# A change to a kernel

A Trainium2 kernel in Tile. Each change is traced through the code before it is run; then its result is given, and at the end why.

## The inputs

From the reference program:

~~~python
D_MODEL = 1024
BATCH = 1
SEQ = 256
DEPTH = 1
N_MIXERS = 2
D_RNN = 1280
LRU_BLOCKS = 16
LRU_BLOCK_W = D_RNN // LRU_BLOCKS
CONV_W = 4
LRU_C = 8.0
N_HEADS = 16
N_KV_HEADS = 4
HEAD_DIM = 64
GROUP = N_HEADS // N_KV_HEADS
WINDOW = 128
ATT_BLOCK = WINDOW
Q_DIM = N_HEADS * HEAD_DIM
KV_DIM = N_KV_HEADS * HEAD_DIM
QKV_DIM = Q_DIM + 2 * KV_DIM
N_GROUPS = 4
EXPERTS_PER_GROUP = 8
N_EXPERTS = N_GROUPS * EXPERTS_PER_GROUP
TOP_K = 2
D_EXPERT = 512
MOE_BLOCK = 128
ALPHA = (2 * DEPTH) ** 0.25
BETA = (8 * DEPTH) ** -0.25
LN_EPS = 1e-5
N_REC_LAYERS = (DEPTH + N_MIXERS - 1) // N_MIXERS
N_ATT_LAYERS = DEPTH // N_MIXERS
DEPTH_2 = 2
ALPHA_2 = (2 * DEPTH_2) ** 0.25
BETA_2 = (8 * DEPTH_2) ** -0.25
N_A = (DEPTH_2 + 1) // 2
N_B = DEPTH_2 // 2
D_FF = 2816
ML_HEADS = 4
ML_DQK = D_MODEL // (2 * ML_HEADS)
ML_DV = D_MODEL // ML_HEADS
ML_QK = ML_HEADS * ML_DQK
ML_PROJ = 2 * ML_QK + 2 * D_MODEL + 4 * ML_HEADS
CHUNK = 64
N_Q_HEADS = D_MODEL // HEAD_DIM
BLOCK = 128
def setup_inputs(seed=0):
    out = dict(first_inputs(seed))
    for name, value in second_inputs(seed + 1).items():
        if name != "x":
            out[name + "_2"] = value
    return out
def setup_inputs(seed=0):
    import zlib
    import numpy as np
    out = dict(_drawn_inputs(seed))
    spreads = {}
    factors = {'rec_conv_b': 2.821,
     'rec_b_r': 34.006,
     'rec_b_i': 26.102,
     'moe_b_group': 4.853,
     'moe_b_expert': 4.93,
     'ml_norm_g_2': 26.488,
     'at_sink_2': 31.648}
    for name, (base, spread) in spreads.items():
        noise = np.random.default_rng([zlib.crc32(name.encode()), seed]).standard_normal(out[name].shape)
        drawn = base * np.exp(spread * noise) if base else spread * noise
        out[name] = __import__('jax').numpy.asarray(drawn.astype(out[name].dtype))
    for name, factor in factors.items():
        out[name] = (out[name] * factor).astype(out[name].dtype)
    return out
~~~

## The kernel

This version passes the check below. Parts that the changes do not touch are left out, as marked.

~~~python
import math
from contextlib import ExitStack
import numpy as np
import concourse.bass as bass
import concourse.tile as tile
from concourse import mybir
F32 = mybir.dt.float32
F16 = mybir.dt.float16
I32 = mybir.dt.int32
AF = mybir.ActivationFunctionType
OP = mybir.AluOpType
AX = mybir.AxisListType.X
P = 128
S = 256
D = 1024
KD = D // P
NT = S // P
# ... lines 18 to 22 left out
D_EXP = 512
# ... lines 24 to 29 left out
EPS = 1e-5
ALPHA1 = 2.0 ** 0.25
ALPHA2 = 4.0 ** 0.25
WIN = 128
BIG = 1e30
SW = 256.0
SX = 16.0
SH = 4.0
SY = 4.0
CE = 2048
GATE_PAIRS = [[kt for kt in range(CT)
               if any((kt * P) // BW <= n <= (kt * P + P - 1) // BW
                      for n in range((m * P) // BW, (m * P + P - 1) // BW + 1))]
              for m in range(CT)]
N_PAIRS = sum(len(x) for x in GATE_PAIRS)
GATE_M_PER_CHUNK = 5
GATE_COLS = max(sum(len(x) for x in GATE_PAIRS[m:m + GATE_M_PER_CHUNK])
                for m in range(0, CT, GATE_M_PER_CHUNK)) * P
class Stream:
    def __init__(self, nc, spool, hpool, ns, nh):
        self.nc, self.spool, self.hpool = nc, spool, hpool
        self.cap = {"s": ns, "h": nh}
        self.live = {"s": [], "h": []}
        self.chunks = []
        self.stage = {}
        self.pair = {}
        self.dma_at = 0
# ... lines 57 to 62 stand in the diff
    def _slot(self, pool, c, dtype):
        live = self.live[pool]
        while live and live[0][1]:
            live.pop(0)
        if len(live) >= self.cap[pool]:
            return None
        live.append([c, False])
        if pool == "s":
            return self.spool.tile([P, CE], F32, tag="w", name=f"ws{c}")
        if dtype == F32:
            return self.hpool.tile([P, CE], F32, tag="wp", name=f"wm{c}")
        return self.hpool.tile([P, 2, CE], F16, tag="wp", name=f"wp{c}")
    def _free(self, pool, c):
        for e in self.live[pool]:
            if e[0] == c:
                e[1] = True
    def loads(self):
        while self.dma_at < len(self.chunks):
            c = self.dma_at
# ... lines 82 to 93 stand in the diff
            return False
        ap, cols, kind, pool = self.chunks[c]
        if kind == "raw":
            self.prep_at += 1
            return True
        if c not in self.stage:
            self.loads()
            if c not in self.stage:
                return False
        t = self._slot("h", c, F16)
        if t is None:
            return False
        w = self.stage.pop(c)
        scale = kind
        h = cols // 2
        for a, b in ((0, h), (h, cols)):
            self.nc.scalar.activation(t[:, 0, a:b], w[:, a:b], AF.Copy, scale=scale)
            self.nc.vector.scalar_tensor_tensor(t[:, 1, a:b], w[:, a:b], scale, t[:, 0, a:b],
                                                op0=OP.mult, op1=OP.subtract)
        self.pair[c] = t
        self._free(pool, c)
        self.prep_at += 1
        return True
    def pump(self, n=1):
        self.loads()
        if not self.hold:
            for _ in range(n):
                if self.prep_at >= self.limit or not self.prep_one():
                    break
        self.loads()
    def get(self, c):
        while self.prep_at <= c:
            if not self.prep_one():
                raise RuntimeError(f"chunk {c} cannot be had")
        self.loads()
        if self.chunks[c][2] == "raw":
            return self.stage[c]
        return self.pair[c]
# ... lines 132 to 138 stand in the diff
class Build:
    def __init__(self, tc, ins, out, ns=7, nh=7, stages=None):
        self.tc, self.nc, self.i, self.out = tc, tc.nc, ins, out
        self.ns, self.nh = ns, nh
        self.stages = stages
    def mm3(self, ps, w, x, first, last, swap=False):
        mm = self.nc.tensor.matmul
        wh, wl = w
        xh, xl = x
        a = ((wh, xh), (wl, xh), (wh, xl))
        for n, (l, r) in enumerate(a):
            mm(ps, l, r, start=first and n == 0, stop=last and n == 2)
    def run(self):
        with ExitStack() as ctx:
            tc, nc = self.tc, self.nc
            ctx.enter_context(tc.manual_schedule())
            self.cp = ctx.enter_context(tc.tile_pool(name="cp", bufs=1))
            self.act = ctx.enter_context(tc.tile_pool(name="act", bufs=1))
            sp = ctx.enter_context(tc.tile_pool(name="sp", bufs=self.ns))
            hp = ctx.enter_context(tc.tile_pool(name="hp", bufs=self.nh))
            self.pj = ctx.enter_context(tc.tile_pool(name="pj", bufs=4, space=bass.MemoryType.PSUM))
            self.po = ctx.enter_context(tc.tile_pool(name="po", bufs=1, space=bass.MemoryType.PSUM))
            self.st = Stream(nc, sp, hp, self.ns, self.nh)
            self.plan()
            self.consts()
            self.body()
    def bank(self, name):
        return self.pj.tile([P, 512], F32, tag="pj", name=name)
    def plan(self):
        st, i = self.st, self.i
        self.c = {}
        def seq(key, ap, kind):
            self.c[key] = [st.add(ap[n], ap.shape[-1], kind) for n in range(ap.shape[0])]
        self.c["x"] = [st.add(i["xt"], CE, "raw")]
        w = i["rec_in"]
        seq("rec_in_r", w[0:CT // 2], SW)
        self.c["gates"] = [st.add(i["rec_gate"][n], GATE_COLS, "raw") for n in range(i["rec_gate"].shape[0])]
        seq("rec_in_g", w[CT // 2:], SW)
        seq("rec_out", i["rec_out"], SW)
# ... lines 178 to 187 stand in the diff
            seq(("ffn_in", f), i["ffn_in"][f], SW)
            seq(("ffn_out", f), i["ffn_out"][f], SW)
            if f == 0:
                seq("ml_g", i["ml_g"], SW)
                seq("ml_qk", i["ml_qk"], SW)
                seq("ml_vo", i["ml_vo"], SW)
                seq("ml_out", i["ml_out"], SW)
            if f == 2:
                seq("at_qkv", i["at_qkv"], SW)
                seq("at_out", i["at_out"], SW)
    def const_tile(self, shape, dtype, name):
        return self.cp.tile(shape, dtype, name=name)
    def consts(self):
        nc, i = self.nc, self.i
        self.st.loads()
        jp = self.const_tile([P, P], I32, "jp")
        nc.gpsimd.iota(jp, pattern=[[1, P]], base=0, channel_multiplier=-1)
        self.ident = self.const_tile([P, P], F32, "ident")
        nc.vector.tensor_scalar(self.ident, jp, 0.0, None, op0=OP.is_equal)
        self.jp = jp
        self.rp = self.const_tile([P, 9, CT], F32, "rp")
        nc.scalar.dma_start(self.rp, i["rec_par"])
        self.lnc = self.const_tile([P, 2, 8, KD], F32, "lnc")
        nc.scalar.dma_start(self.lnc, i["ln_col"])
        self.lns = self.const_tile([P, 2, 8, KD], F32, "lns")
        nc.vector.tensor_scalar(self.lns, self.lnc, SX, None, op0=OP.mult)
        self.mhalf = self.const_tile([P, 1], F32, "mhalf")
        nc.gpsimd.memset(self.mhalf, -0.5)
        self.gb = self.const_tile([64, 2], F32, "gb")
        nc.scalar.dma_start(self.gb, i["ml_gb"])
# ... lines 218 to 225 stand in the diff
        self.lnr = t
    def rstd(self, out, var, eps):
        nc = self.nc
        nc.gpsimd.tensor_scalar_add(out, var, eps)
# ... lines 230 to 236 stand in the diff
        return r, mv
    def ln_stats(self, n, tt, r, make):
        nc = self.nc
        stt = self.act.tile([P, 2, 6], F32, tag="bst", bufs=2, name=f"bst{n}_{tt}")
        mv = self.act.tile([P, 3], F32, tag="mv", bufs=2, name=f"mv{n}_{tt}")
        for m in make:
            m()
        for h in range(2):
            nc.vector.bn_stats(stt[:, h], r[:, h * 512:(h + 1) * 512])
        nc.vector.bn_aggr(mv[:, 0:2], stt)
        return mv
    def ln_z(self, z, r, mv, eps):
        self.rstd(mv[:, 2:3], mv[:, 1:2], eps)
        for h in range(2):
            s = slice(h * 512, (h + 1) * 512)
            self.nc.vector.tensor_scalar(z[:, s], r[:, s], mv[:, 0:1], mv[:, 2:3], op0=OP.subtract, op1=OP.mult)
        return z
    def ln_t(self, n, tt, z, split=True):
        nc = self.nc
        tab = self.lns if split else self.lnc
        xs = self.act.tile([P, KD, P], F32, tag="xs", bufs=2, name=f"xs{n}_{tt}")
        t0 = tt * P
        ps = [self.po.tile([P, 512], F32, tag=f"po{tt}{h}", name=f"lt{n}_{tt}{h}") for h in range(2)]
        for h in range(2):
            for k in range(4):
                kk = 4 * h + k
                nc.tensor.transpose(ps[h][:, k * P:(k + 1) * P], z[:, kk * P:(kk + 1) * P], self.ident)
        for h in range(2):
            for k in range(4):
                kk = 4 * h + k
                src, g, b = ps[h][:, k * P:(k + 1) * P], tab[:, 0, n, kk:kk + 1], tab[:, 1, n, kk:kk + 1]
                if k == 3:
                    nc.scalar.activation(xs[:, kk, :], src, AF.Identity, scale=g, bias=b)
                else:
                    nc.vector.tensor_scalar(xs[:, kk, :], src, g, b, op0=OP.mult, op1=OP.add)
            if split:
                ks = slice(4 * h, 4 * h + 4)
                nc.scalar.activation(self.xh[:, ks, t0:t0 + P], xs[:, ks, :], AF.Copy)
        if split:
            for h in range(2):
                ks = slice(4 * h, 4 * h + 4)
                nc.vector.tensor_tensor(self.xl[:, ks, t0:t0 + P], xs[:, ks, :], self.xh[:, ks, t0:t0 + P],
                                        op=OP.subtract)
        return xs
    def ln_x(self, tt, z):
        nc = self.nc
        nc.gpsimd.tensor_tensor(self.xa[:, tt], z, self.lnr[:, 0], op=OP.mult)
        nc.gpsimd.tensor_tensor(self.xa[:, tt], self.xa[:, tt], self.lnr[:, 1], op=OP.add)
    def ln_final(self, tt, r, mv, eps):
# ... lines 286 to 288 left out
        for s in sl:
            nc.vector.scalar_tensor_tensor(r[:, s], r[:, s], mv[:, 0:1], self.lnr[:, 0, s], op0=OP.subtract, op1=OP.mult)
        for n, s in enumerate(sl):
            nc.vector.scalar_tensor_tensor(r[:, s], r[:, s], mv[:, 2:3], self.lnr[:, 1, s], op0=OP.mult, op1=OP.add)
            (nc.sync, nc.scalar)[n].dma_start(self.out[tt * P:(tt + 1) * P, s], r[:, s])
    def x3(self, k, ts=slice(0, S)):
        return self.xh[:, k, ts], self.xl[:, k, ts]
    def wpair(self, t, a, b):
        return t[:, 0, a:b], t[:, 1, a:b]
    def out_proj(self, n, key, yh, yl, nk, scale, alpha, fill, split=True, final=False, order=None, hooks={}):
        nc, st = self.nc, self.st
        ids = self.c[key]
        lead = min(6, nk - 1)
        po = [[self.po.tile([P, 512], F32, tag=f"po{t}{h}", name=f"po{n}_{t}{h}") for h in range(2)] for t in range(2)]
        used = {}
        def step(t, k):
            c = ids[k // 2]
            w = st.get(c)
            o = (k % 2) * D
# ... lines 308 to 310 left out
            used[c] = used.get(c, 0) + 1
# ... lines 312 to 345 left out
        st.hold = False
# ... lines 347 to 352 left out
    def rglru(self):
        nc, st, i = self.nc, self.st, self.i
        with ExitStack() as ctx:
            wk = ctx.enter_context(self.tc.tile_pool(name="rg", bufs=2))
            xc = wk.tile([P, CT, S], F32, bufs=1, name="xc")
            aa = wk.tile([P, CT, S], F32, bufs=1, name="aa")
            vv = wk.tile([P, CT, S], F32, bufs=1, name="vv")
            mm_ = wk.tile([P, CT, S], F32, bufs=1, name="mm_")
            self.ln_rows(0)
            self.router_consts()
            cw, cb, br, bi, lam = 0, 4, 5, 6, 7
            xw = st.get(self.c["x"][0]).rearrange("p (k s) -> p k s", k=KD)
            for h in range(2):
                s = slice(4 * h, 4 * h + 4)
                nc.scalar.activation(self.xh[:, s], xw[:, s], AF.Copy, scale=SX)
                nc.vector.scalar_tensor_tensor(self.xl[:, s], xw[:, s], SX, self.xh[:, s], op0=OP.mult,
# ... lines 369 to 371 left out
            def proj(key, m, pump=True):
                c = self.c[key][m // 2]
                w = st.get(c)
                p = self.bank(f"pr{key}{m}")
                for k in range(KD):
                    a = ((m % 2) * KD + k) * P
                    self.mm3(p[:, :S], self.wpair(w, a, a + P), xp(k), k == 0, k == KD - 1)
# ... lines 379 to 383 left out
            st.get(self.c["rec_in_r"][0])
            rp = self.rp
            g = wk.tile([P, 6, CT], F32, bufs=1, name="rgp")
# ... lines 387 to 394 left out
            xrp = [wk.tile([P, S + 4], F32, bufs=1, name=f"xrp{n}") for n in range(3)]
# ... lines 396 to 399 left out
            def gate(m):
                c = self.c["gates"][m // GATE_M_PER_CHUNK]
                w = st.get(c)
                n0 = sum(len(GATE_PAIRS[q]) for q in range(m - m % GATE_M_PER_CHUNK, m))
                p = self.bank(f"pg{m}")
                for gi in range(2):
                    cc = self.c["gates"][gi * 2 + m // GATE_M_PER_CHUNK]
                    w = st.get(cc)
# ... lines 408 to 445 left out
            yb = {}
            def mix(m):
                nc.vector.tensor_tensor(vv[:, m], vv[:, m], mm_[:, m], op=OP.mult)
                nc.vector.tensor_tensor_scan(vv[:, m], aa[:, m], vv[:, m], 0.0, op0=OP.mult, op1=OP.add)
                yb[m] = wk.tile([P, S], F32, name=f"yy{m}", tag="ti")
                nc.vector.scalar_tensor_tensor(yb[m], vv[:, m], 0.5 * SY, gl[m], op0=OP.mult, op1=OP.mult)
                nc.scalar.activation(yh[:, m], yb[m], AF.Copy)
            def low(m):
                nc.vector.tensor_tensor(yl[:, m], yb[m], yh[:, m], op=OP.subtract)
# ... lines 455 to 457 left out
            yy = mm_.bitcast(F16)
# ... lines 459 to 469 left out
            self.xs = {}
            def fill(tt, part, xs):
                self.xs[tt] = xs
                if part == 1:
                    return
                for k in range(KD):
                    nc.tensor.matmul(self.logits[:, tt * 36:tt * 36 + 36], xs[:, k], self.wr[:, k], start=k == 0,
                                     stop=k == KD - 1)
            self.wr = self.act.tile([P, KD, 36], F32, name="wr")
            nc.scalar.dma_start(self.wr, i["moe_r"])
            self.out_proj(0, "rec_out", yh, yl, CT, SY * SW, ALPHA1, fill, split=False)
    def softplus(self, pool, z, shape, name):
        nc = self.nc
        t = [pool.tile(shape, F32, bufs=1, name=f"{name}{n}") for n in range(4)]
# ... lines 484 to 488 left out
        V = nc.vector
        V.scalar_tensor_tensor(t[0], z, -1.0, z, op0=OP.mult, op1=OP.max)
        nc.scalar.activation(t[0], t[0], AF.Exp, scale=-1.0)
        V.tensor_scalar(t[1], t[0], 2.0, None, op0=OP.add)
        V.reciprocal(t[1], t[1])
        V.tensor_tensor(t[0], t[0], t[1], op=OP.mult)
        V.tensor_tensor(t[1], t[0], t[0], op=OP.mult)
# ... lines 496 to 498 left out
        V.scalar_tensor_tensor(t[2], t[2], 2.0, t[0], op0=OP.add, op1=OP.mult)
    def router_consts(self):
        nc = self.nc
        V = nc.vector
        T = lambda shape, name: self.cp.tile(shape, F32, name=name)
# ... lines 504 to 508 left out
        V.tensor_scalar(self.j32, self.jf, float(CAP), None, op0=OP.mult)
# ... lines 510 to 512 left out
        V.tensor_scalar(self.tri, self.jp, 0.0, None, op0=OP.is_gt)
# ... lines 514 to 517 left out
    def router(self, wk):
        nc = self.nc
        T = lambda shape, name: wk.tile(shape, F32, bufs=1, name=name)
        V = nc.vector
# ... lines 522 to 552 left out
        V.tensor_tensor(ge, G, gm.to_broadcast([P, NT, 4]), op=OP.subtract)
# ... lines 554 to 562 left out
        V.scalar_tensor_tensor(sl, ov, 1e6, sl, op0=OP.mult, op1=OP.add)
        slot = T([P, NT, 2], "slot")
# ... lines 565 to 567 left out
                V.scalar_tensor_tensor(tmp[:, 2 * n + t], M[:, n, t], 1.0, sl[:, t], op0=OP.mult, op1=OP.mult,
                                       accum_out=slot[:, t, n:n + 1])
        def gates():
            gg = T([P, NT, 1], "gg")
            V.tensor_reduce(gg, ge, axis=AX, op=OP.add)
            V.reciprocal(gg, gg)
            V.tensor_scalar(gt[:, :, 0:1], gt[:, :, 1:2], 1.0, None, op0=OP.add)
            V.reciprocal(gt[:, :, 0:1], gt[:, :, 0:1])
            V.tensor_tensor(gt[:, :, 0:1], gt[:, :, 0:1], gg, op=OP.mult)
            V.tensor_tensor(gt[:, :, 1:2], gt[:, :, 1:2], gt[:, :, 0:1], op=OP.mult)
        def spill():
            gov, gov2, cnt = T([P, NT, 32], "gov"), T([P, NT, 32], "gov2"), T([P, 1], "cnt")
            for n, d in enumerate((gov, gov2)):
                V.tensor_tensor(d, M[:, n], ov, op=OP.mult)
            V.tensor_tensor(ov, gov, gov2, op=OP.add)
            V.tensor_reduce(cnt, ov, axis=mybir.AxisListType.XY, op=OP.add)
            for n, d in enumerate((gov, gov2)):
                V.tensor_tensor(d, d, gt[:, :, n:n + 1].to_broadcast([P, NT, 32]), op=OP.mult)
            V.tensor_tensor(gov, gov, gov2, op=OP.add)
            pf = self.bank("flag")
            nc.tensor.matmul(pf[:, 0:1], ones, cnt, start=True, stop=True)
            flag = wk.tile([P, 1], I32, bufs=1, name="flag")
            V.tensor_copy(flag, pf[:, 0:1])
            return gov, flag
        return slot, gt, gates, spill
    def moe(self, fill):
        nc, st, i = self.nc, self.st, self.i
# ... lines 595 to 608 stand in the diff
                og = wk.tile([P, NT, P], F32, name=f"og{q}", tag="og")
                t2 = wk.tile([P, NT, P], F32, name=f"ot{q}", tag="ot")
                for t in range(NT):
                    V.tensor_scalar(og[:, t], jq, sq[:, q, t, 0:1], None, op0=OP.is_equal)
                    V.tensor_scalar(t2[:, t], jq, sq[:, q, t, 1:2], None, op0=OP.is_equal)
                V.tensor_tensor(oh, og, t2, op=OP.add)
                xg = wk.tile([P, KD, P], F32, name=f"xg{q}", tag="xg")
                for h in range(2):
                    p = self.bank(f"xg{q}_{h}")
                    for k in range(4):
                        kk = 4 * h + k
                        for t in range(NT):
                            nc.tensor.matmul(p[:, k * P:(k + 1) * P], self.xa[:, t, kk * P:(kk + 1) * P], oh[:, t],
                                             start=t == 0, stop=t == NT - 1)
                    V.tensor_copy(xg[:, 4 * h:4 * h + 4], p.rearrange("p (k s) -> p k s", k=4))
                if q == 0:
                    gates()
                for t in range(NT):
                    V.tensor_scalar(og[:, t], og[:, t], gt[:, t, 0:1], None, op0=OP.mult)
                    V.scalar_tensor_tensor(og[:, t], t2[:, t], gt[:, t, 1:2], og[:, t], op0=OP.mult, op1=OP.add)
                p = self.bank(f"st{q}")
                for t in range(NT):
                    nc.tensor.transpose(p[:, t * P:(t + 1) * P], og[:, t], self.ident)
                sT = wk.tile([P, S], F32, name=f"sT{q}", tag="sT")
                nc.scalar.activation(sT, p[:, :S], AF.Copy)
                return xg, sT
            def quad_in(q, xg):
                hp = {}
                for m in ("w1", "w3"):
                    hp[m] = self.bank(f"h{m}{q}")
                for h in range(2):
                    for m in ("w1", "w3"):
                        ws = [st.get(self.c["moe"][q, m, h, e]) for e in range(4)]
                        for k in range(4):
                            for e in range(4):
                                r = slice(e * CAP, (e + 1) * CAP)
                                nc.tensor.matmul(hp[m][r, :], xg[:, 4 * h + k, r], ws[e][:, k * 512:(k + 1) * 512],
                                                 start=h == 0 and k == 0, stop=h == 1 and k == 3)
# ... lines 647 to 653 stand in the diff
            def quad_t(q, hd):
# ... lines 655 to 661 stand in the diff
                yp = [self.po.tile([P, 512], F32, tag=f"po0{n}", name=f"yp{q}_{n}") for n in range(2)]
                for h in range(2):
                    ws = [st.get(self.c["moe"][q, "w2", h, e]) for e in range(4)]
                    for k in range(2):
                        for n in range(2):
                            for e in range(4):
                                r = slice(e * CAP, (e + 1) * CAP)
                                nc.tensor.matmul(yp[n][r, :], hT[:, 2 * h + k, r],
                                                 ws[e][:, k * D + n * 512:k * D + n * 512 + 512],
                                                 start=h == 0 and k == 0, stop=h == 1 and k == 1)
# ... lines 672 to 678 stand in the diff
            def combine(q, y, sT):
                last = q == nq - 1
                for t in range(NT):
                    for n in range(2):
                        c = self.po.tile([P, 512], F32, tag=f"po1{n}", name=f"cb{q}_{t}{n}")
                        s = slice(n * 512, (n + 1) * 512)
                        nc.tensor.matmul(c, sT[:, t * P:(t + 1) * P], y[:, s], start=True, stop=True)
                        V.tensor_tensor(acc[:, t, s], acc[:, t, s], c, op=OP.add)
            nxt = select(0)
            prev = None
# ... lines 689 to 698 stand in the diff
                    combine(*prev)
                hT = quad_t(q, hd)
# ... lines 701 to 708 stand in the diff
            st.prep_one()
            self.ln_t(1, 0, zs[0])
            self.ln_x(0, zs[0])
            st.prep_one()
            fill(0, 0, None)
            mv = self.ln_stats(1, 1, acc[:, 1], [])
            self.ln_z(zs[1], acc[:, 1], mv, EPS)
            st.prep_one()
            self.ln_t(1, 1, zs[1])
            self.ln_x(1, zs[1])
            st.prep_one()
            st.hold = False
# ... lines 721 to 735 stand in the diff
                    ps = self.bank(f"ovp{f}")
                    for n_, m in enumerate(("w1", "w3")):
                        for h in range(2):
                            src = flat[m][:, h, :].rearrange("p (k c) -> p k c", k=4)[:, :, f * P:(f + 1) * P]
                            nc.sync.dma_start(wb[h].rearrange("p (k c) -> p k c", k=4), src)
                        for t in range(NT):
                            for k in range(KD):
                                nc.tensor.matmul(ps[:, n_ * S + t * P:n_ * S + (t + 1) * P],
                                                 wb[k // 4][:, (k % 4) * P:(k % 4 + 1) * P], self.xs[t][:, k],
                                                 start=k == 0, stop=k == KD - 1)
                    nc.scalar.activation(sg, ps[:, :S], AF.Silu)
                    V.tensor_tensor(hT[:, f], sg, ps[:, S:], op=OP.mult)
                for nn in range(2):
                    ps = [self.bank(f"ovo{nn}{t}") for t in range(NT)]
                    for f in range(4):
                        nc.sync.dma_start(wb[f % 2], flat["w2"][:, f // 2, (f % 2) * D + nn * 512:(f % 2) * D + nn * 512 + 512])
                        for t in range(NT):
                            nc.tensor.matmul(ps[t], hT[:, f, t * P:(t + 1) * P], wb[f % 2], start=f == 0, stop=f == 3)
                    for t in range(NT):
                        s = slice(nn * 512, nn * 512 + 512)
                        V.scalar_tensor_tensor(acc[:, t, s], ps[t], gov[:, t, 0:1], acc[:, t, s], op0=OP.mult, op1=OP.add)
                V.tensor_copy(g2[:, :, 0:N_EXP - 1], gov[:, :, 1:N_EXP])
                V.tensor_copy(gov[:, :, 0:N_EXP - 1], g2[:, :, 0:N_EXP - 1])
    def ffn_fill(self, f):
        st = self.st
        self.__dict__.setdefault("jb", {})
        def fill(tt, part, xs):
            for j in range(2 * part, 2 * part + 2):
                w = st.get(self.c["ffn_in", f][j])
                if tt == 0:
                    self.jb[f, j] = self.bank(f"j{f}_{j}")
                for a in range(2):
                    self.ffn_mm(self.jb[f, j], w, a, slice(tt * P, (tt + 1) * P))
                if tt == 1:
# ... lines 770 to 773 left out
    def ffn_mm(self, p, w, a, ts):
        for k in range(KD):
            o = (k * 2 + a) * P
            self.mm3(p[:, a * S + ts.start:a * S + ts.stop], self.wpair(w, o, o + P), self.x3(k, ts), k == 0,
                     k == KD - 1)
    def ffn(self, f, n, nfill, final=False):
        nc, st = self.nc, self.st
        with ExitStack() as ctx:
            wk = ctx.enter_context(self.tc.tile_pool(name=f"ff{f}", bufs=3))
            self.ln_rows(n)
            hh = wk.tile([P, NF, S], F16, bufs=1, name=f"hh{f}")
            hl = wk.tile([P, NF, S], F16, bufs=1, name=f"hl{f}")
            inv = 1.0 / (SX * SW)
            hv = {}
            def evac(j, p):
                sg = wk.tile([P, S], F32, name=f"sg{f}_{j}", tag="sg")
                nc.scalar.activation(sg, p[:, :S], AF.Silu, scale=inv)
                hv[j] = wk.tile([P, S], F32, name=f"hv{f}_{j}", tag="hv")
                nc.vector.scalar_tensor_tensor(hv[j], p[:, S:], SH * inv, sg, op0=OP.mult, op1=OP.mult)
# ... lines 793 to 797 left out
            for j in range(NF):
# ... lines 799 to 802 left out
                w = st.get(c)
                p = self.bank(f"j{f}_{j}")
# ... lines 805 to 811 left out
    def ml_fill(self):
        st = self.st
        self.mb = {}
        def fill(tt, part, xs):
            ts = slice(tt * P, (tt + 1) * P)
            if tt == 0:
                for n in (0, 1) if part == 0 else (2, 3):
                    self.mb[n] = self.bank(f"mb{n}")
            if part == 0:
                c = self.c["ml_g"][0]
                w = st.get(c)
                for a in range(2):
                    for k in range(KD):
                        o = (k * 2 + a) * 64
                        self.mm3(self.mb[0][0:64, a * S + tt * P:a * S + (tt + 1) * P], self.wpair(w, o, o + 64),
                                 self.x3(k, ts), k == 0, k == KD - 1)
                if tt == 1:
                    st.done(c)
                    self.ml_gates()
            for m in (0, 1) if part == 0 else (2, 3, 4, 5):
                self.qk_mm(self.mb[1 + m // 2], m, ts, "ml_qk", tt == 1)
        return fill
    def ml_gates(self):
        V = self.nc.vector
# ... lines 836 to 841 left out
        self.st.hold = True
    def qk_mm(self, p, m, ts, key, last):
        st = self.st
        c = self.c[key][m // 2]
        w = st.get(c)
        b = (m % 2) * S
        for k in range(KD):
            o = ((m % 2) * KD + k) * P
            self.mm3(p[:, b + ts.start:b + ts.stop], self.wpair(w, o, o + P), self.x3(k, ts), k == 0, k == KD - 1)
# ... lines 851 to 853 left out
    def mlstm(self, n, nfill):
        nc, st, i = self.nc, self.st, self.i
        V = nc.vector
        inv = 1.0 / (SX * SW)
        with ExitStack() as ctx:
            wk = ctx.enter_context(self.tc.tile_pool(name="ml", bufs=2))
            self.ln_rows(n)
            one = lambda shape, name, dtype=F32: wk.tile(shape, dtype, bufs=1, name=name)
            ng = one([P, D], "ng")
            nc.gpsimd.dma_start(ng, i["ml_ng"].to_broadcast([P, D]))
            yh = one([P, KD, S], "myh", F16)
            yl = one([P, KD, S], "myl", F16)
# ... lines 866 to 881 left out
            ks = inv * (D // (2 * H)) ** -0.5
# ... lines 883 to 897 left out
            def tok_proj(h, j):
                c = self.c["ml_vo"][2 * h + j]
                w = st.get(c)
                p = self.bank(f"vo{h}{j}")
                for t in range(NT):
                    for k in range(KD):
                        self.mm3(p[:, t * DV:(t + 1) * DV], self.x3(k, slice(t * P, (t + 1) * P)),
                                 self.wpair(w, k * DV, (k + 1) * DV), k == 0, k == KD - 1)
# ... lines 906 to 916 left out
            def emit_w(h):
# ... lines 918 to 938 left out
                for d in range(2):
                    for t in range(NT):
                        V.tensor_tensor(w[:, d, t], w[:, d, t], ps[:, t * S + t * P:t * S + t * P + P], op=OP.mult)
                    s, tt = (0, 1) if d == 0 else (1, 0)
                    V.tensor_tensor(w[:, d, 2], w[:, d, 2], ps[:, s * S + tt * P:s * S + tt * P + P], op=OP.mult)
# ... lines 944 to 1021 left out
            self.out_proj(n, "ml_out", yh, yl, KD, SY * SW, ALPHA2, nfill, order=order,
                          hooks={4: lambda: emit_y(H - 2, hn2), 8: lambda: emit_y(H - 1, hn)})
    def at_fill(self):
        self.ab = {}
        def fill(tt, part, xs):
            ts = slice(tt * P, (tt + 1) * P)
            for m in range(4 * part, 4 * part + 4):
                if tt == 0 and m % 2 == 0:
                    self.ab[m // 2] = self.bank(f"ab{m}")
                self.qk_mm(self.ab[m // 2], m, ts, "at_qkv", tt == 1)
        return fill
    def attention(self, n, nfill):
        nc, st, i = self.nc, self.st, self.i
        V = nc.vector
        inv = 1.0 / (SX * SW)
        NPR = NQ // 2
        with ExitStack() as ctx:
            wk = ctx.enter_context(self.tc.tile_pool(name="at", bufs=2))
            self.ln_rows(n)
            one = lambda shape, name, dtype=F32: wk.tile(shape, dtype, bufs=1, name=name)
# ... lines 1042 to 1045 left out
            oh = one([P, KD, S], "aoh", F16)
            ol = one([P, KD, S], "aol", F16)
# ... lines 1048 to 1052 left out
            V.tensor_scalar(nv, nd, -(WIN + 0.5), -1e33, op0=OP.is_lt, op1=OP.mult)
            V.tensor_tensor(nd, nd, nv, op=OP.add)
            def evac_qk(dst, p, scale):
                nc.scalar.activation(dst, p.rearrange("p (h s) -> p h s", h=2), AF.Copy, scale=scale)
            qs = inv * HD ** -0.5
            evac_qk(kT, self.ab[0], inv)
            for m2 in range(3):
                evac_qk(qT[:, 2 * m2:2 * m2 + 2], self.ab[m2 + 1], qs)
            def q_proj(m2):
                p = self.bank(f"aq{m2}")
                for m in range(2 * m2 + 2, 2 * m2 + 4):
                    self.qk_mm(p, m, slice(0, S), "at_qkv", True)
                evac_qk(qT[:, 2 * m2:2 * m2 + 2], p, qs)
            def v_proj():
                c = self.c["at_qkv"][5]
                w = st.get(c)
                p = self.bank("av")
                for t in range(NT):
                    for k in range(KD):
                        self.mm3(p[:, t * S:(t + 1) * S], self.x3(k, slice(t * P, (t + 1) * P)),
                                 self.wpair(w, k * S, (k + 1) * S), k == 0, k == KD - 1)
                st.done(c)
                st.pump(2)
                nc.scalar.activation(vv, p.rearrange("p (t d) -> p t d", t=NT), AF.Copy, scale=inv)
            def heads(pr):
                kt, x = divmod(pr, 4)
                return 8 * kt + x, 8 * kt + 4 + x
# ... lines 1080 to 1086 stand in the diff
                for a, hd in enumerate(heads(pr)):
                    nc.gpsimd.tensor_scalar(bt[:, a], nd, 2.0 ** (-8.0 * (hd + 1) / NQ), None, op0=OP.mult)
                ps = {}
                for a in range(2):
                    ps[a] = self.po.tile([P, 512], F32, tag=f"po{pr % 2}{a}", name=f"asc{pr}{a}")
                for t in range(NT):
                    for a in range(2):
                        r = slice(a * HD, (a + 1) * HD)
                        nc.tensor.matmul(ps[a][:, t * S:(t + 1) * S], qT[r, pr, t * P:(t + 1) * P], kT[r, kt],
                                         start=True, stop=True)
                for t in range(NT):
                    for a in range(2):
                        V.tensor_tensor_reduce(e[:, t, a], ps[a][:, t * S:(t + 1) * S],
                                               bt[:, a, (1 - t) * P:(1 - t) * P + S], 1.0, -3e38, op0=OP.add,
                                               op1=OP.max, accum_out=sm[:, 0, 2 * t + a:2 * t + a + 1])
                V.tensor_tensor(sm[:, 0], sm[:, 0], sk[:, pr], op=OP.max)
                V.tensor_tensor(sm[:, 2], sk[:, pr], sm[:, 0], op=OP.subtract)
                V.tensor_scalar(sm[:, 1], sm[:, 0], -1.0, None, op0=OP.mult)
                nc.scalar.activation(sm[:, 3], sm[:, 2], AF.Exp)
                for t in range(NT):
                    for a in range(2):
                        c = 2 * t + a
                        nc.scalar.activation(e[:, t, a], e[:, t, a], AF.Exp, bias=sm[:, 1, c:c + 1],
                                             accum_out=sm[:, 4, c:c + 1])
                E_[pr], R_[pr] = e, sm
            DG = {}
            def diag(pr):
# ... lines 1114 to 1120 left out
            def turn(pr):
                e, dg = E_.pop(pr), DG.pop(pr)
                for a in range(2):
# ... lines 1124 to 1128 left out
                    x = wk.tile([P, NT, S], F32, name=f"apT{pr}{a}", tag="apT", bufs=4)
# ... lines 1130 to 1175 left out
            self.out_proj(n, "at_out", oh, ol, KD, SY * SW, ALPHA2, nfill,
                          hooks={0: lambda: tail(0), 2: lambda: tail(1), 5: lambda: tail(2)})
    def body(self):
        self.rglru()
        self.moe(self.ffn_fill(0))
# ... lines 1181 to 1186 left out
def tiles(w, cols=P):
# ... lines 1188 to 1197 left out
def layout(x, rec_w_in, rec_conv_w, rec_conv_b, rec_w_r, rec_b_r, rec_w_i, rec_b_i, rec_lambda, rec_w_out,
# ... lines 1199 to 1204 left out
    o["xt"] = x.T.reshape(KD, P, S).transpose(1, 0, 2).reshape(P, KD * S)
    o["x_tok"] = x.reshape(NT, P, D).transpose(1, 0, 2)
# ... lines 1207 to 1226 left out
    o["moe_r"] = np.concatenate([np.asarray(moe_w_group)[0], np.asarray(moe_w_expert)[0]], 1).reshape(
        KD, P, 36).transpose(1, 0, 2)
    o["moe_rb"] = np.concatenate([np.asarray(moe_b_group)[0], np.asarray(moe_b_expert)[0]])[None]
    for n, w in (("w1", moe_w1), ("w3", moe_w3)):
        o["moe_" + n] = np.asarray(w)[0].reshape(N_EXP, 2, 4, P, D_EXP).transpose(0, 1, 3, 2, 4).reshape(
            N_EXP, 2, P, CE)
    o["moe_w2"] = np.asarray(moe_w2)[0].reshape(N_EXP, 2, 2, P, D).transpose(0, 1, 3, 2, 4).reshape(N_EXP, 2, P, CE)
    g = np.concatenate([np.asarray(ln_g)[0], np.asarray(ln_g_2).reshape(6, D)])
    b = np.concatenate([np.asarray(ln_b)[0], np.asarray(ln_b_2).reshape(6, D)])
    gb = np.stack([g, b])
    o["ln_col"] = gb.reshape(2, 8, KD, P).transpose(3, 0, 1, 2)
    o["ln_row"] = gb.transpose(1, 0, 2)
    wi = np.asarray(ffn_w_in_2).reshape(4, KD, P, 2, NF, P)
    o["ffn_in"] = wi.transpose(0, 4, 2, 1, 3, 5).reshape(4, NF, P, CE)
    o["ffn_out"] = np.stack([rows2(w) for w in np.asarray(ffn_w_out_2).reshape(4, D_FF, D)])
    w = np.asarray(ml_w_in_2)[0]
    nqk = D // 2
    o["ml_qk"] = pack2(tiles(w[:, :2 * nqk]))
    v, og = tiles(w[:, 2 * nqk:2 * nqk + D], DV), tiles(w[:, 2 * nqk + D:2 * nqk + 2 * D], DV)
    o["ml_vo"] = np.stack([v, og], 1).reshape(2 * H, P, CE)
    wg = w[:, 2 * nqk + 2 * D:].reshape(KD, P, 4, H)
    gw = np.zeros((P, KD, 2, 64), f)
# ... lines 1249 to 1254 left out
    o["ml_g"] = gw.reshape(1, P, KD * 2 * 64)
# ... lines 1256 to 1259 left out
    order = [hd for pr in range(NQ // 2) for hd in (8 * (pr // 4) + pr % 4, 8 * (pr // 4) + 4 + pr % 4)]
    wq = w[:, :D].reshape(D, NQ, HD)[:, order].reshape(D, D)
    wk, wv = w[:, D:D + S], w[:, D + S:]
    qkv = np.concatenate([pack2(tiles(wk)), pack2(tiles(wq)), tiles(wv, S).reshape(1, P, CE)])
    o["at_qkv"] = qkv
    o["at_out"] = rows2(np.asarray(at_w_out_2)[0].reshape(NQ, HD, D)[order].reshape(D, D))
# ... lines 1266 to 1268 left out
def kernel(**inputs):
# ... lines 1270 to 1275 left out
    out = nc.dram_tensor("out_0_dram", (S, D), F32, kind="ExternalOutput").ap()
# ... lines 1277 to 1279 left out
    return r.results[0]["out_0_dram"].reshape(1, S, D)
~~~

## The check

Each version is built for the chip and then run in the instruction-level simulator with its race detector on. The run must end, and the outputs must be finite and agree with the reference within bounds. A version can fail by a data race, a semaphore race, a deadlock, NaN or inf, wrong values, a read of memory that it has not written, or a refusal by the build. The simulator fills memory that was never written with NaN and refuses most reads of bytes that still belong to an earlier tile. Tile gives a tile its slot at its first write; tiles of one tag take their slots in the order in which the code first writes them, while other ready work may be reordered; a deadlock over slots is found when the kernel is built.

## Change 1, to the kernel above

~~~diff
--- before.py
+++ after.py
@@ -57,6 +57,7 @@
         self.prep_at = 0
         self.hold = False
         self.limit = 0
+        self.given = {}
     def add(self, ap, cols, kind, pool="s"):
         self.chunks.append((ap, cols, kind, pool))
         return len(self.chunks) - 1
@@ -82,12 +83,15 @@
             ap, cols, kind, pool = self.chunks[c]
             if pool == "h" and any(x[2] != "raw" for x in self.chunks[self.prep_at:c]):
                 return
-            t = self._slot(pool, c, F32)
+            t = self.given.get(pool) if pool not in self.cap else self._slot(pool, c, F32)
             if t is None:
                 return
             self.stage[c] = t
             self.nc.sync.dma_start(t[:, :cols], ap)
             self.dma_at += 1
+    def give(self, name, ap):
+        self.given[name] = ap
+        self.loads()
     def prep_one(self):
         c = self.prep_at
         if c >= len(self.chunks):
@@ -132,7 +136,8 @@
     def done(self, c):
         if self.chunks[c][2] == "raw":
             self.stage.pop(c, None)
-            self._free(self.chunks[c][3], c)
+            if self.chunks[c][3] in self.cap:
+                self._free(self.chunks[c][3], c)
         else:
             self.pair.pop(c, None)
             self._free("h", c)
@@ -178,10 +183,13 @@
         n = 0
         self.c["moe"] = {}
         cyc = ["s"] * self.ns + ["h"] * self.nh
+        first = cyc + ["hx", "acc", "xhl", "y", "r", "lnr"]
         for q in range(N_EXP // 4):
             for m, h in (("w1", 0), ("w3", 0), ("w1", 1), ("w3", 1), ("w2", 0), ("w2", 1)):
                 for e in range(4):
-                    self.c["moe"][q, m, h, e] = st.add(i["moe_" + m][4 * q + e, h], CE, "raw", cyc[n % len(cyc)])
+                    self.c["moe"][q, m, h, e] = st.add(i["moe_" + m][4 * q + e, h], CE, "raw",
+                                                             first[n] if n < len(first) else
+                                                             cyc[(n - len(first)) % len(cyc)])
                     n += 1
         self.moe_first, self.moe_last = self.c["moe"][0, "w1", 0, 0], len(st.chunks) - 1
         for f in range(4):
@@ -218,8 +226,10 @@
         self.sk = self.const_tile([P, NQ // 2, 4], F32, "sk")
         self.xa = self.act.tile([P, NT, D], F32, name="xa")
         nc.scalar.dma_start(self.xa, i["x_tok"])
-        self.xh = self.act.tile([P, KD, S], F16, name="xh")
-        self.xl = self.act.tile([P, KD, S], F16, name="xl")
+        self.xhl = self.act.tile([P, CE], F32, name="xhl")
+        xhl = self.xhl.bitcast(F16).rearrange("p (a k s) -> p a k s", a=2, k=KD)
+        self.xh, self.xl = xhl[:, 0], xhl[:, 1]
+        self.rr = self.act.tile([P, NT, D], F32, name="rr")
     def ln_rows(self, n):
         t = self.act.tile([P, 2, D], F32, tag="lnr", name=f"lnr{n}")
         self.nc.gpsimd.dma_start(t, self.i["ln_row"][n:n + 1].to_broadcast([P, 2, D]))
@@ -230,7 +240,7 @@
         nc.gpsimd.tensor_tensor(out, out, self.mhalf.to_broadcast(list(out.shape)), op=OP.pow)
     def ln_a(self, n, tt, src, rc):
         nc = self.nc
-        r = self.act.tile([P, D], F32, tag="r", bufs=2, name=f"r{n}_{tt}")
+        r = self.rr[:, tt]
         mv = self.ln_stats(n, tt, r, [
             lambda h=h: nc.vector.scalar_tensor_tensor(r[:, h * 512:(h + 1) * 512], self.xa[:, tt, h * 512:(h + 1) * 512],
                                                        rc, src[h], op0=OP.mult, op1=OP.add) for h in range(2)])
@@ -595,14 +605,20 @@
         V = nc.vector
         with ExitStack() as ctx:
             wk = ctx.enter_context(self.tc.tile_pool(name="mo", bufs=2))
+            flat = lambda t: t.rearrange("p a b -> p (a b)")
+            acc = wk.tile([P, NT, D], F32, bufs=1, name="acc")
+            yb = wk.tile([P, 2, D], F32, bufs=1, name="yb")
+            hx = wk.tile([P, 4, D_EXP], F32, bufs=1, name="hx")
             slot, gt, gates, spill = self.router(wk)
-            acc = wk.tile([P, NT, D], F32, bufs=1, name="acc")
+            lnr = self.act.tile([P, 2, D], F32, tag="lnr", name="lnrw")
+            for n, t in (("hx", flat(hx)), ("acc", flat(acc)), ("xhl", self.xhl), ("y", flat(yb)), ("r", flat(self.rr)),
+                         ("lnr", flat(lnr))):
+                st.give(n, t)
             nq = N_EXP // 4
             jq = self.jq
             sq = wk.tile([P, nq, NT, 2], F32, bufs=1, name="sq")
             for q in range(nq):
                 V.tensor_scalar(sq[:, q], slot, float(-P * q), None, op0=OP.add)
-            self.ln_rows(1)
             nc.scalar.dma_start(self.sk, i["at_sink"].to_broadcast([P, NQ // 2, 4]))
             def select(q):
                 oh = wk.tile([P, NT, P], F32, name=f"oh{q}", tag="oh")
@@ -647,7 +663,7 @@
                         for e in range(4):
                             st.done(self.c["moe"][q, m, h, e])
                         st.loads()
-                hd = wk.tile([P, D_EXP], F32, name=f"hd{q}", tag="hd")
+                hd = hx[:, q % 2]
                 nc.scalar.activation(hd, hp["w1"], AF.Silu)
                 V.tensor_tensor(hd, hd, hp["w3"], op=OP.mult)
                 return hd
@@ -655,7 +671,7 @@
                 p = self.bank(f"ht{q}")
                 for k in range(4):
                     nc.tensor.transpose(p[:, k * P:(k + 1) * P], hd[:, k * P:(k + 1) * P], self.ident)
-                hT = wk.tile([P, 4, P], F32, name=f"hT{q}", tag="hT")
+                hT = hx[:, 2 + q % 2].rearrange("p (k s) -> p k s", k=4)
                 nc.scalar.activation(hT, p.rearrange("p (k s) -> p k s", k=4), AF.Copy)
                 return hT
             def quad_out(q, hT, sT):
@@ -672,7 +688,7 @@
                     for e in range(4):
                         st.done(self.c["moe"][q, "w2", h, e])
                     st.loads()
-                y = wk.tile([P, D], F32, name=f"y{q}", tag="y")
+                y = yb[:, q % 2]
                 for n in range(2):
                     nc.scalar.activation(y[:, n * 512:(n + 1) * 512], yp[n], AF.Copy)
                 return y
@@ -689,10 +705,6 @@
             for q in range(nq):
                 xg, sT = nxt
                 hd = quad_in(q, xg)
-                if q == 0:
-                    V.tensor_scalar(acc, self.xa, ALPHA1, None, op0=OP.mult)
-                    gov, flag = spill()
-                    self.overflow(wk, acc, gov, flag)
                 if q + 1 < nq:
                     nxt = select(q + 1)
                 if prev:
@@ -701,8 +713,14 @@
                 if q == nq - 1:
                     st.limit = len(st.chunks)
                 prev = (q, quad_out(q, hT, sT), sT)
+                if q == 0:
+                    V.tensor_scalar(acc, self.xa, ALPHA1, None, op0=OP.mult)
+                    gov, flag = spill()
+                    self.overflow(wk, acc, hx, yb, gov, flag)
+                if q == 3:
+                    self.ln_rows(1)
             combine(*prev)
-            zs = [self.act.tile([P, D], F32, tag="r", bufs=2, name=f"mz{t}") for t in range(NT)]
+            zs = [self.rr[:, t] for t in range(NT)]
             st.hold = True
             mv = self.ln_stats(1, 0, acc[:, 0], [])
             self.ln_z(zs[0], acc[:, 0], mv, EPS)
@@ -721,15 +739,15 @@
             fill(0, 1, None)
             fill(1, 0, None)
             fill(1, 1, None)
-    def overflow(self, wk, acc, gov, flag):
+    def overflow(self, wk, acc, hx, yb, gov, flag):
         nc, i = self.nc, self.i
         V = nc.vector
         n = nc.values_load(flag[0:1, 0:1], min_val=0, max_val=2 * S)
         with self.tc.If(n > 0):
-            hT = wk.tile([P, 4, S], F32, tag="y", name="ovh")
-            sg = wk.tile([P, S], F32, tag="sT", name="ovs")
+            hT = yb[:, 1].rearrange("p (k s) -> p k s", k=4)
+            sg = hx[:, 0, 0:S]
             g2 = wk.tile([P, NT, N_EXP], F32, bufs=1, name="ovg")
-            wb = [wk.tile([P, 512], F32, tag=g, name="ovw" + g) for g in ("hd", "hT")]
+            wb = [hx[:, 1], hx[:, 3]]
             with self.tc.For_i(0, N_EXP, 1) as e:
                 flat = {m: i["moe_" + m][bass.ds(e, 1)].rearrange("a h p c -> p (a h) c") for m in ("w1", "w3", "w2")}
                 for f in range(4):
@@ -1080,7 +1098,10 @@
             E_, R_, PT = {}, {}, {}
             def score(pr):
                 kt = pr // 4
-                e = self.act.tile([P, D], F32, tag="xs" if pr % 2 else "r", bufs=2, name=f"ae{pr}")
+                if pr % 2:
+                    e = self.act.tile([P, D], F32, tag="xs", bufs=2, name=f"ae{pr}")
+                else:
+                    e = self.rr[:, pr // 2 % 2]
                 e = e.rearrange("p (t a s) -> p t a s", t=NT, a=2)
                 sm = wk.tile([P, 6, 4], F32, name=f"asm{pr}", tag="asm", bufs=4)
                 bt = wk.tile([P, 2, 3 * P], F32, name=f"abt{pr}", tag="abt")
~~~

### Trace

1. The hunks in order.
- `Stream.__init__` gains `given`.
- `loads` takes a borrowed access pattern when the pool name is not "s" or "h"; `give` adds one. `done` skips `_free` for such names.
- `plan` routes MoE chunks 0 to 19 through `first` and the rest through `cyc` with an offset of 20.
- `xh`/`xl` become F16 views of one tile `xhl`. `rr` replaces tag "r" in `ln_a`, in `zs` and in even `score(pr)`.
- `moe` allocates `acc`, `yb` and `hx` as fixed tiles, lends six buffers, and replaces tags "hd", "hT" and "y".
- `ln_rows(1)` moves to q == 3. The `acc` start, `spill` and `overflow` move behind `quad_out(0)`, and `overflow` works in `hx` and `yb`.

2. The chunk map, by hand, with ns = nh = 7.
- Chunks 0-6 go to s and 7-13 to h. Then 14 is hx, 15 acc, 16 xhl, 17 y, 18 r, 19 lnr.
- Quad 0 consumes w1h0 = 0-3, w3h0 = 4-7, w1h1 = 8-11, w3h1 = 12-15, w2h0 = 16-19, w2h1 = 20-23.
- So hx and acc hold w3h1 e2 and e3, and the other four hold w2h0.
- `n < len(first)` is true only for n below 20, so no borrowed name recurs.

3. Can `get` find a chunk absent from `stage`?
- Chunk 20 is the first with `cyc[0]`, an s slot. It needs chunk 0 at the front of `live["s"]` marked free, and the `st.done` loop after w1h0 does that.
- Chunk 27 is `cyc[7]`, an h slot, and needs chunk 7, done with w3h0.
- A middle one, 100, is `cyc[80 % 14]` = `cyc[10]`, h, and reuses the place of chunk 86, which is consumed fourteen chunks earlier.
- The last, 191, is `cyc[171 % 14]` = `cyc[3]`, s.
- Frees of the MoE chunks within each pool follow load order, so `live.pop(0)` does not stick on them. Later ffn chunks use the default "s" and meet places that quad 7 has finished.

4. Does the load stall at 14 before the names are given?
- `self.given.get(pool)` gives None and `loads` returns without moving `dma_at`. Each `give` calls `loads` again, so hx, acc, xhl, y, r and lnr go out in chunk order, or later if earlier chunks still wait.
- The h test on unprepared chunks touches only pool "h".
- All six names are given before `select(0)` and `quad_in(0)`. The raw branch of `prep_one` only counts, so `get` is satisfied.

5. Shapes of the loans.
- `flat` of [P,2,1024] and of [P,4,512] is [P,2048], equal to CE; `xhl` is [P,2048] F32.
- `xhl.bitcast(F16)` has 4096 elements, equal to 2·8·256; `xl` starts at byte 4096, aligned.
- `ws[e]` is sliced as `k * 512` or `k * D + n * 512`, at most 2048. These operands are F32 in SBUF on all partitions, legal for a moving operand.

6. hx and yb: is a weight overwritten before its matmul reads it?
- `hd = hx[:, 0]` is written after the w3h1 matmuls that read chunk 14. The write depends on `hp["w1"]`, and Tile also records the write-after-read on `hx`, so it waits for PE.
- `hT = hx[:, 2]` follows through `quad_t`.
- Chunk 17 in `yb` is read in the first half of `quad_out(0)`; `y = yb[:, 0]` is written after both halves.
- For q = 1 the slices are hx[:,1], hx[:,3] and yb[:,1]; q = 2 returns to the first set. `combine` of quad 0 reads yb[:,0] during q = 1, before q = 2 writes it.

7. acc: chunk 15 is read in `quad_in(0)`. `V.tensor_scalar(acc, self.xa, ALPHA1, ...)` now follows `quad_out(0)`. Is there an earlier `combine`? `prev` is None at q = 0, and quad 0 is combined at q = 1, after the initial value. `xa` is first rewritten by `ln_x(0, zs[0])` after the loop. The order is sound.

8. xhl: do the matmuls of rglru or anything in moe still need `xh`?
- The first `fill` of `out_proj(0, ...)` uses `xs[:, k]` and `self.wr`, and that call passes `split=False`, presumably forwarded to `ln_t`; those lines are left out. `give` stands after rglru, so rglru's reads of the views come first.
- The next writer is `ln_t(1, 0, ...)` after quad 7, and the ffn fill reads only after it.
- The load is an F32 write over bytes last accessed as F16. Both are views of one tile, so the dependency is taken on it.

9. r and lnr.
- `rr` was last used as the normalised rows of layer norm 0, read by transposes and `ln_x`; the load of chunk 18 waits on those.
- `lnrw` has tag "lnr" with one slot. Its first write is the chunk 19 load, after `lnr0`'s last reader, and its readers end in `quad_out(0)`.
- `ln_rows(1)` at q = 3 writes `lnr1` after that release. First writes run lnr0, lnrw, lnr1, as the code writes them, so no slot cycle forms.
- `self.lnr` is next read in `ln_x(0, ...)`, when it is lnr1.

10. rr in place of a rotation. The former tag had two buffers; the uses alternate: tt 0, 1; zs 0, 1; then in attention pr = 0, 2, 4, 6 maps to 0, 1, 0, 1. Does a reader of `score(pr)` come in program order after `score(pr + 4)` writes? With the two-slot tag such a late reader could have made a slot cycle in the build, and the same distance of two uses now applies. The new write takes a write-after-read wait instead of a slot wait, so the values stay ordered for readers that come before it in program order.

11. The overflow block.
- It overwrites hx[:,0], hx[:,1], hx[:,3] and yb[:,1]. What is live there after `quad_out(0)`? hd of quad 0 is spent in `quad_t`, hT (hx[:,2]) in `quad_out`, and the live y is yb[:,0], which is not touched.
- `hT` has 4·256 = 1024 elements of yb[:,1]; `sg` is 256 of 512; each `wb` is 512.
- Every one is written inside before it is read. `self.xs` stays live, because the next "xs" tile comes from `ln_t(1, 0)`.
- PSUM comes from `bank`, while `yp` sits in po0 banks; distinct live tiles share no bank.

12. spill moved behind `select(1)`. `gates()` already ran in `select(0)`, so `gt` has its final value both before and after the move. Besides its own tiles `select(1)` only reads `gt`, `sq`, `jq`, `xa` and `self.ident`; `spill` reads `M`, `ov`, `gt` and `ones`. Some router lines are left out, but the printed tiles have distinct names with `bufs=1`.

13. Can sync block itself before the branch? Every load emitted by then waits on matmuls or releases emitted before it, ending with `quad_out(0)`, and the flag needs only router data and PE. No wait points past the `If`.

14. Space: tags hd 4 KiB, hT 4 and y 8 are replaced by hx 8 and yb 8; xh + xl is 8 against xhl 8; r is 8 against rr 8; acc is unchanged. There is no growth.

15. Weighing: no fault was found. The riskiest access is the lending of `hx` and `acc` as weights, both later overwritten; the `first` list limited by `n < len(first)` and the placing of the `acc` start behind `quad_out(0)` close it. Residual doubt lies in the left-out lines and in dependency tracking through the reinterpreted view. The forecast is a pass.

Verdict before the run: it passes the check (chance of passing: 85 in 100).

### Result

The version passed the check.

## Why change 1 passed

A near version deadlocked:

~~~text
DeadlockException: Deadlock detected!
Tile ovs_1627 (needed by I-1626, BassTileConditionalBlock from kernel.py::746) is waiting for a slot of tag 'sT' of pool 'mo' (bufs=2); all of that tag's slots are held by sT0_1411, sT1_1545.
If the tiles on a line above must be live at the same time, raise bufs= for their tag or give some of them another tag.
  line 1298, in kernel: with tile.TileContext(nc) as tc:
~~~

From that version to this one:

~~~diff
--- before.py
+++ after.py
@@ -746,5 +746,5 @@
         with self.tc.If(n > 0):
             hT = yb[:, 1].rearrange("p (k s) -> p k s", k=4)
-            sg = wk.tile([P, S], F32, tag="sT", name="ovs")
+            sg = hx[:, 0, 0:S]
             g2 = wk.tile([P, NT, N_EXP], F32, bufs=1, name="ovg")
             wb = [hx[:, 1], hx[:, 3]]
~~~

The place most open to failure is the move of `self.overflow(...)` from before `nxt = select(q + 1)` to after `quad_out(0, ...)`.

At the new place `select(0)` and `select(1)` have both written an `sT` tile. `sT0` is still needed, because `combine(*prev)` for quad 0 runs only in the trip q = 1, after the `If`. `sT1` is needed one trip later. The pool "mo" has `bufs=2`, so tag "sT" has no free slot inside the `If`.

The near version kept `sg = wk.tile([P, S], F32, tag="sT", name="ovs")`. Its message says that `ovs` waits for a slot of 'sT' with all slots "held by sT0_1411, sT1_1545", and that the waiter is the conditional block. The release of `sT0` lies behind the block that waits for it, so the build finds a cycle. The rule, that a tag has `bufs` slots held until their readers are done, is in the message and the code.

`sg = hx[:, 0, 0:S]` needs no slot. Its bytes held `hd` of quad 0, last read by the transposes in `quad_t`. In the kernel before the change the same tagged `sg` was safe: the block stood before `select(1)`, so only `sT0` was live.

On a chip. No chip run of this version is shown, and a pass in the simulator leaves that open.

The trace in hindsight. The forecast was right. Step 11 checks the scratch bytes of the moved block: `sg` is 256 of 512 in `hx[:, 0]`, whose `hd` is spent in `quad_t`. Step 13 adds "No wait points past the `If`", which holds for this version.

Neither step asks why `sg` left tag "sT", or notes that `sT0` and `sT1` are both live at the new place. The slot risk is thus closed only through the buffer choice, without being named.

Step 8 rested on a guess ("presumably forwarded to `ln_t`"), step 12 partly on left-out router lines, and step 10 on a slot argument while parts of `turn` are left out. The pass settles these for the checker only.

To carry over. When a conditional block is moved later past code that allocates rotating tiles, count for each tag used inside it how many slots are still held by tiles read after the block, and check that as many are left as the block needs for its own tiles of that tag.
